# A change to a kernel

A Trainium2 kernel in raw Bass. Each change is traced through the code before it is run; then its result is given, and at the end why.

## The inputs

From the reference program:

~~~python
D_MODEL = 1024
BATCH = 1
SEQ = 256
DEPTH = 4
N_MIXERS = 3
N_FOX_LAYERS = (DEPTH + 2) // 3
N_HGRN_LAYERS = (DEPTH + 1) // 3
N_CONV_LAYERS = DEPTH // 3
FOX_HEADS = 16
FOX_HEAD_DIM = D_MODEL // FOX_HEADS
FOX_BLOCK = 128
FOX_IN_WIDTH = 3 * D_MODEL + FOX_HEADS
FORGET_BIAS_INIT = 1.0
HGRN_EXPAND = 128
HGRN_HEADS = D_MODEL // HGRN_EXPAND
HGRN_KEY_DIM = HGRN_EXPAND
HGRN_VAL_DIM = D_MODEL // HGRN_HEADS
HGRN_KEY_WIDTH = HGRN_HEADS * HGRN_KEY_DIM
HGRN_VAL_WIDTH = HGRN_HEADS * HGRN_VAL_DIM
HGRN_IN_WIDTH = 2 * HGRN_KEY_WIDTH + 2 * HGRN_VAL_WIDTH
HGRN_CHUNK = 64
CONV_WIDTH = 3
N_GROUPS = 4
EXPERTS_PER_GROUP = 8
N_EXPERTS = N_GROUPS * EXPERTS_PER_GROUP
TOP_K = 2
EXPERT_DIM = 256
DEEPNORM_ALPHA = (2 * DEPTH) ** 0.25
DEEPNORM_BETA = (8 * DEPTH) ** -0.25
LN_EPS = 1e-5
RMS_EPS = 1e-6
kernel_name = 'hybrid_fox_hgrn2_shortconv_hmoe_deepnorm'
_drawn_inputs = setup_inputs
def setup_inputs(seed: int = 0) -> dict:
    key = jax.random.key(seed)
    ks = jax.random.split(key, 22)
    d = D_MODEL
    return {
        'x': _normal(ks[0], (BATCH, SEQ, d), 1.0),
        'ln_mix_g': 1.0 + _normal(ks[1], (DEPTH, d), 0.02),
        'ln_mix_b': _normal(ks[2], (DEPTH, d), 0.02),
        'ln_ffn_g': 1.0 + _normal(ks[3], (DEPTH, d), 0.02),
        'ln_ffn_b': _normal(ks[4], (DEPTH, d), 0.02),
        'fox_w_in': _normal(ks[5], (N_FOX_LAYERS, d, FOX_IN_WIDTH), d ** -0.5),
        'fox_b_f': FORGET_BIAS_INIT + _normal(ks[6], (N_FOX_LAYERS, FOX_HEADS), 0.1),
        'fox_w_out': _normal(ks[7], (N_FOX_LAYERS, d, d), d ** -0.5 * DEEPNORM_BETA),
        'hgrn_w_in': _normal(ks[8], (N_HGRN_LAYERS, d, HGRN_IN_WIDTH), d ** -0.5),
        'hgrn_lb_logits': _normal(ks[9], (DEPTH, HGRN_KEY_WIDTH), 0.1),
        'hgrn_norm_g': 1.0 + _normal(ks[10], (N_HGRN_LAYERS, HGRN_VAL_DIM), 0.02),
        'hgrn_w_out': _normal(ks[11], (N_HGRN_LAYERS, HGRN_VAL_WIDTH, d), HGRN_VAL_WIDTH ** -0.5 * DEEPNORM_BETA),
        'conv_w_in': _normal(ks[12], (N_CONV_LAYERS, d, 3 * d), d ** -0.5),
        'conv_w': _normal(ks[13], (N_CONV_LAYERS, CONV_WIDTH, d), CONV_WIDTH ** -0.5),
        'conv_w_out': _normal(ks[14], (N_CONV_LAYERS, d, d), d ** -0.5 * DEEPNORM_BETA),
        'moe_w_group': _normal(ks[15], (DEPTH, d, N_GROUPS), d ** -0.5),
        'moe_b_group': _normal(ks[16], (DEPTH, N_GROUPS), 0.01),
        'moe_w_expert': _normal(ks[17], (DEPTH, d, N_EXPERTS), d ** -0.5),
        'moe_b_expert': _normal(ks[18], (DEPTH, N_EXPERTS), 0.01),
        'moe_w_gate': _normal(ks[19], (DEPTH, N_EXPERTS, d, EXPERT_DIM), d ** -0.5),
        'moe_w_up': _normal(ks[20], (DEPTH, N_EXPERTS, d, EXPERT_DIM), d ** -0.5),
        'moe_w_down': _normal(ks[21], (DEPTH, N_EXPERTS, EXPERT_DIM, d), EXPERT_DIM ** -0.5 * DEEPNORM_BETA),
    }
def setup_inputs(seed=0):
    import zlib
    import numpy as np
    out = dict(_drawn_inputs(seed))
    spreads = {}
    factors = {'fox_b_f': 3.877,
     'hgrn_lb_logits': 6.402,
     'hgrn_norm_g': 7.12,
     'moe_b_group': 8.0,
     'moe_b_expert': 8.0}
    for name, (base, spread) in spreads.items():
        noise = np.random.default_rng([zlib.crc32(name.encode()), seed]).standard_normal(out[name].shape)
        drawn = base * np.exp(spread * noise) if base else spread * noise
        out[name] = __import__('jax').numpy.asarray(drawn.astype(out[name].dtype))
    for name, factor in factors.items():
        out[name] = (out[name] * factor).astype(out[name].dtype)
    return out
~~~

## The kernel

This version passes the check below. Parts that the changes do not touch are left out, as marked.

~~~python
import math
from contextlib import ExitStack
import numpy as np
import concourse.bass as bass
from concourse import mybir
F32 = mybir.dt.float32
I32 = mybir.dt.int32
ACT = mybir.ActivationFunctionType
ALU = mybir.AluOpType
AX = mybir.AxisListType.X
P = 128
D = 1024
KD = D // P
T = 256
TC = T // P
DEPTH = 4
HEADS, HD = 16, 64
# ... lines 18 to 22 left out
FC = ED // P
HB = 512
NH = D // HB
# ... lines 26 to 70 left out
NM = NL - DIRECT
def constants():
# ... lines 73 to 82 left out
    for m in LEVELS:
# ... lines 84 to 86 left out
        earlier = (j < mid) & (i > j) & (i < mid)
        spans.append(later | earlier)
        masks.append((block_i == block_j) & (i < mid) & (j >= mid))
# ... lines 90 to 96 left out
    return np.concatenate([np.asarray(a, np.float32) for a in parts.values()], 1), at
CONST, CONST_AT = constants()
EARLY_AT = 6160
# ... lines 100 to 117 stand in the diff
    def rot(n, base=0):
# ... lines 119 to 127 stand in the diff
        if kind == 0:
            for name, drainer in (("q", "A"), ("k", "V")):
                for m in range(4):
                    f.add((name, l, m), rot(8), drainer)
                if name == "q":
                    f.add(("f", l), rot(8), "V")
            f.add(("cum", l), rot(8), "V")
            for h in range(NH):
                for c in range(TC):
                    f.add(("v", l, h, c), rot(8), "A")
            for h in range(HEADS + 3):
                if h < HEADS:
                    f.add(("S", l, h), rot(8), "V")
# ... lines 141 to 188 left out
FILLS = plan()
def build(nc, a, out):
    with ExitStack() as ctx:
        def sb(name, shape, dt=F32):
            return ctx.enter_context(nc.sbuf_tensor(name, shape, dt))
        def sem(name):
            return ctx.enter_context(nc.semaphore(name))
        ring = sb("ring", [P, RING, UNIT])
        x = sb("x", [P, TC, D])
        xT = sb("xT", [P, KD, T])
        affine_t = sb("affine_t", [P, 2 * DEPTH, 2, KD])
# ... lines 200 to 207 left out
        psum = ctx.enter_context(nc.psum_tensor("psum", [P, 8, HB], F32))
# ... lines 209 to 211 left out
        ln_eps = table("eps")
# ... lines 213 to 267 left out
        mv = region(small, 24, [TC, 2])
        ve = region(small, 28, [TC])
        lnv = region(small, 30, [TC])
        rstd = region(small, 32, [TC])
        nt = region(small, 34, [TC])
        nmr = region(small, 36, [TC])
# ... lines 274 to 302 left out
        x_in = [sem(f"x_in{c}") for c in range(TC)]
# ... lines 304 to 307 left out
        bank_filled = sem("bank_filled")
        drained_by = {"A": sem("drained_act"), "V": sem("drained_dve")}
        x_ready, z_ready = [sem(f"x_ready{c}") for c in range(TC)], sem("z_ready")
        nmr_ready, last_ready = sem("nmr_ready"), sem("last_ready")
        var_ready, seed_ready = sem("var_ready"), sem("seed_ready")
# ... lines 313 to 330 left out
        out_written = sem("out_written")
        def spare(sems):
# ... lines 333 to 340 stand in the diff
            return unit_in[SLOT_OF[unit]], 16 * NTH[unit]
        def slot(*unit):
# ... lines 343 to 346 left out
        def mix_used(l, m):
# ... lines 348 to 351 left out
            if name in "vig" or (kind == 1 and name == "f"):
                return filled((("fg" if name == "f" else name), l, m % 2, TC - 1))
            return filled((name, l, 2 * (m % 2) + 1))
# ... lines 355 to 425 left out
        def _(pool):
# ... lines 427 to 439 left out
            pool.dma_start(affine_t[:].rearrange("p j g k -> p (j g k)"), a["affine"]).then_inc(affine_in, 16)
            for l in range(DEPTH):
                kind, j = KINDS[l], KINDS[:l].count(KINDS[l])
                if kind == 0:
                    if l:
                        pool.wait_ge(x_ready[1], 4 * l - 2)
# ... lines 446 to 450 left out
                if l:
                    pool.wait_ge(*filled(("logits", l - 1)))
                pool.dma_start(w_router[:, :, 0:NG], a["moe_w_group"][l].rearrange("(k p) c -> p k c", p=P)).then_inc(w_r_in, 16)
                pool.dma_start(w_router[:, :, NG:], a["moe_w_expert"][l].rearrange("(k p) c -> p k c", p=P)).then_inc(w_r_in, 16)
                if l:
                    pool.wait_ge(x_ready[1], 4 * l)
                if kind == 0:
                    nc.gpsimd.memset(qa[64:66, :, :], 1.0).then_inc(ones_set, 1)
                    pool.wait_ge(*drained(("f", l)))
                    nc.gpsimd.memset(ka[64:66, :, :], 1.0).then_inc(ones_set, 1)
                    pool.wait_ge(ones_set, 2 * (j + 1))
                    pool.wait_ge(*drained(("cum", l)))
                    pool.dma_start(qa[65:66, :, :], cum[0:HEADS, 0:1, :]).then_inc(cum_in, 16)
                    pool.dma_start(ka[64:65, :, :], cum[0:HEADS, 1:2, :]).then_inc(cum_in, 16)
                elif kind == 1:
                    for h in range(HH):
                        pool.wait_ge(*drained(("E", l, h, TC - 1, 1)))
                        for i, m in enumerate(LEVELS):
# ... lines 469 to 477 left out
        def _(pe):
            for s in (first["hT_filled"], more["hT_filled"], more["unit_used"], more["combined"]):
                pe.sem_inc(s, FREE)
            pe.wait_ge(const_in, 16)
# ... lines 482 to 488 stand in the diff
            def transposes(key, parts):
                free(key)
# ... lines 491 to 508 stand in the diff
                for m in range(2):
                    key = (name, l, m0 + m)
                    free(key)
                    for s in range(2):
                        if (l, n) == (0, 0) and 2 * m + s:
                            pe.wait_ge(part_in[2 * m + s - 1], 16)
                        for k in range(KD):
# ... lines 516 to 518 left out
                            last = nc.tensor.matmul(bank(key, T, s * T), w[:, 2 * m + s, k, :], xT[:, k, :],
                                                    start=(k == 0), stop=(k == KD - 1))
                    last.then_inc(bank_filled, 1)
            def tokens_unit(l, n, name, h):
                pe.wait_ge(*landed("mix", l, n))
                w = slot("mix", l, n).rearrange("p (k c) -> p k c", k=KD)
                for c in range(TC):
                    key = (name, l, h, c)
                    free(key)
                    for k in range(KD):
                        if n == 0:
                            wait_xT(2 * l - 1, c, k)
                        last = nc.tensor.matmul(bank(key), xT[:, k, c * P:(c + 1) * P], w[:, k, :],
                                                start=(k == 0), stop=(k == KD - 1))
                    last.then_inc(bank_filled, 1)
            def residual(chunks=range(TC)):
                for c in chunks:
                    for k in range(KD):
                        nc.tensor.matmul(psum[:, 4 + NH * c + k // 4, k % 4 * P:(k % 4 + 1) * P], xT[:, k, c * P:(c + 1) * P], alpha_i,
                                         start=(k % 4 == 0), stop=False, skip_group_check=True)
            def output_projection(l, lhs):
                for h in range(NH):
                    n = IN_UNITS[KINDS[l]] + h
                    pe.wait_ge(*landed("mix", l, n))
# ... lines 543 to 548 stand in the diff
                            last.then_inc(z_ready, 1)
                    if h == 0:
                        last.then_inc(half_ready, 1)
            def o_transposes(l, ready):
                for c in range(TC):
                    pe.wait_ge(*ready(c))
                    for half in range(2):
                        transposes(("oT", l, c, half),
                                   [o_sb[:, c, (4 * half + i) * P:(4 * half + i + 1) * P] for i in range(4)])
            def attention(l, j):
# ... lines 559 to 561 left out
                free(key)
                pe.wait_ge(wf_in, 32 * (j + 1))
                for c in range(TC):
                    for k in range(KD):
                        last = nc.tensor.matmul(bank(key, HEADS, c * HEADS), xT[:, k, c * P:(c + 1) * P], wf[:, k, :],
                                                start=(k == 0), stop=(k == KD - 1))
                last.then_inc(bank_filled, 1)
# ... lines 569 to 576 left out
                nc.tensor.matmul(psum[0:HEADS, FILLS.bank[key], P:T], lf[:, 1, :], tri,
                                 start=False, stop=True).then_inc(bank_filled, 1)
                for m in range(2):
                    tokens_unit(l, 4 + m, "v", m)
                pe.wait_ge(*drained(("q", l, 3)))
                pe.wait_ge(*drained(("k", l, 3)))
                pe.wait_ge(*drained(("v", l, 1, 1)))
                pe.wait_ge(cum_in, 32 * (j + 1))
                for h in range(HEADS + 3):
                    if h < HEADS:
# ... lines 587 to 589 left out
                        nc.tensor.matmul(bank(key, T, P), qa[0:66, h, P:T], ka[0:66, h, :],
                                         start=True, stop=True).then_inc(bank_filled, 1)
                    if 2 <= h < HEADS + 2:
# ... lines 593 to 596 left out
                        for i in range(3):
                            last = nc.tensor.transpose(bank(key, P, i * P), sm[:, g % 3, i * P:(i + 1) * P], ident)
# ... lines 599 to 705 left out
            def gather(sems, n, par, half, to=1):
# ... lines 707 to 709 left out
                for i in range(4):
                    for c in range(TC):
                        xk = x[:, c, (4 * half + i) * P:(4 * half + i + 1) * P]
                        last = nc.tensor.matmul(psum[:, to, i * P:(i + 1) * P], xk, sel[:, par, c, :],
                                                start=(c == 0), stop=(c == TC - 1))
                last.then_inc(sems["gathered"], 1)
            def quad(sems, n, par, slots, ahead, last_quad):
                pe.wait_ge(sems["h_ready"], n + FREE)
                for u in range(GU):
# ... lines 719 to 725 left out
                    for kk in range(KD // GU):
                        k = u * (KD // GU) + kk
                        for e in range(QE):
                            rows = slice(W * e, W * (e + 1))
                            last = nc.tensor.matmul(psum[rows, 0, :].rearrange("p (t f) -> p t f", t=2),
# ... lines 731 to 740 left out
                for c in range(TC):
                    last = nc.tensor.transpose(psum[:, 3, (FC + c) * P:(FC + c + 1) * P], selg[:, par, c, :], ident)
# ... lines 743 to 747 left out
                def down(h):
                    pe.wait_ge(*slots[GU + h][1])
                    w = slots[GU + h][0].rearrange("p (j e c) -> p e j c", e=QE, j=FC)
                    for j in range(FC):
                        if j and h == NH - 1 and last_quad and sems is first:
                            pe.wait_ge(half_in, 16 * (n // NQ + 1))
                        for e in range(QE):
                            rows = slice(W * e, W * (e + 1))
                            last = nc.tensor.matmul(psum[rows, 2 + h, :], hT[:, j, rows], w[:, e, j],
                                                    start=(j == 0), stop=(j == FC - 1))
                    last.then_inc(sems["unit_used"], 1)
                def combine(h):
                    pe.wait_ge(sems[("y0_ready", "y1_ready")[h]], n + (1 + FREE))
                    for c in range(TC):
                        last = nc.tensor.matmul(psum[:, 4 + NH * c + h, :], hT[:, FC + c, :], y_sb[:, h * HB:(h + 1) * HB],
                                                start=False, stop=last_quad, skip_group_check=True)
                        if last_quad and sems is first and h == NH - 1:
                            last.then_inc(z_ready, 1)
                    if last_quad and sems is first and h == 0:
                        last.then_inc(half_ready, 1)
                    return last
                if last_quad:
# ... lines 770 to 772 left out
                    last = combine(1)
                else:
                    for h in range(NH):
                        down(h)
                        last = combine(h)
                if sems is more:
                    last.then_inc(more["combined"], 1)
# ... lines 780 to 785 left out
            def experts_more(l, runs):
                with pe.Fori(0, NW - 1) as w:
                    with pe.Fori(0, NQ) as q:
                        n = runs * MORE + w * NQ + q
# ... lines 790 to 796 stand in the diff
                    attention(l, KINDS[:l].count(0))
                elif KINDS[l] == 1:
                    hgrn(l)
# ... lines 800 to 817 stand in the diff
                nc.tensor.matmul(bank(key, NE), strict, picked[:, 0, :], start=True, stop=True)
                nc.tensor.matmul(bank(key, 2 * NE, NE), ones, picked[:, 0, :].unsqueeze(1).to_broadcast([P, 2, NE]),
                                 start=True, stop=False)
                nc.tensor.matmul(bank(key, NE, NE), strict, picked[:, 1, :], start=False, stop=False)
                nc.tensor.matmul(bank(key, NE, 2 * NE), ones, picked[:, 1, :], start=False, stop=True).then_inc(bank_filled, 1)
                keep_busy(1, FILLS.bank["logits", l])
                free(("moe banks", l))
                experts(l)
                runs = more_path(pe, l, runs, experts_more)
# ... lines 827 to 833 stand in the diff
            def step(ins):
                steps[0] += 1
                ins.then_inc(act_step, 1)
                act.wait_ge(act_step, steps[0])
            def drain(key, dst, src, func=ACT.Copy, **kw):
                act.wait_ge(*filled(key))
# ... lines 840 to 855 stand in the diff
                    drain(key, oT[:, 0:4, c * P:(c + 1) * P], bank(key).rearrange("p (k t) -> p k t", k=4))
            def inverse_roots(of, mid, to, ready, n, done, **kw):
# ... lines 858 to 875 stand in the diff
                step(nc.scalar.activation(lf_t, lf_t, ACT.Exp, scale=-1.0))
                nc.scalar.preload_act_table_set("natural_log")
                nc.scalar.activation(lf_t, lf_t, ACT.Ln, bias=1.0).then_inc(lfe_ready, 1)
                nc.scalar.preload_act_table_set("natural_log_exp_and_others")
                for m in range(4):
                    key = ("q", l, m)
                    act.wait_ge(*filled(key))
                    for s in range(2):
                        ins = nc.scalar.activation(qa[0:HD, 4 * m + s:4 * m + s + 3:2, :],
                                                   psum[HD * s:HD * (s + 1), FILLS.bank[key], :].rearrange("p (m t) -> p m t", m=2),
                                                   ACT.Copy, scale=HD ** -0.5)
                    ins.then_inc(drained_by["A"], 1)
# ... lines 888 to 890 left out
                for h in range(NH):
                    for c in range(TC):
                        drain(("v", l, h, c), v_sb[:, c, h * HB:(h + 1) * HB], bank(("v", l, h, c)))
                for h in range(HEADS + 2):
                    if h >= 2:
                        drain(("PT", l, h - 2), pT[:, h % 2, :], bank(("PT", l, h - 2), 3 * P))
                    if h < HEADS:
                        act.wait_ge(nmax_ready, j * HEADS + h + 1)
                        for c in range(TC):
                            cols = slice(0, P) if c == 0 else slice(P, 3 * P)
                            e = sm[:, h % 3, cols]
                            ins = nc.scalar.activation(e, e, ACT.Exp, scale=-1.0,
                                                       bias=nmax[:, h % 3, c:c + 1], accum_out=psums[:, h, c:c + 1])
                        ins.then_inc(p_ready, 1)
                o_drains(l)
            def hgrn(l):
                for h in range(NH):
                    for s, name in enumerate(("lb", "omlb")):
                        drain((name, l, h), lbs[:, s, h * HB:(h + 1) * HB], bank((name, l, h)))
                for h in range(NH):
                    for c in range(TC):
                        drain(("fg", l, h, c), fg[:, c, h * HB:(h + 1) * HB], bank(("fg", l, h, c)), ACT.Sigmoid)
                nc.scalar.preload_act_table_set("natural_log")
                for m in range(4):
                    drain(("q", l, m), qT[:, 2 * m:2 * m + 2, :], bank(("q", l, m)).rearrange("p (m t) -> p m t", m=2))
# ... lines 916 to 927 left out
                for h in range(HH + 2):
# ... lines 929 to 936 left out
                    if h >= 2:
# ... lines 938 to 940 left out
                        for c in range(TC):
                            ins = nc.scalar.activation(square[:, c, :], bank(("pv", l, g), P, c * P), ACT.Square,
                                                       accum_out=ssq[:, c, g:g + 1])
                        ins.then_inc(ssq_ready, 1)
                inverse_roots(ssq, ssq_t, rms, ssqe_ready, 1, rms_seed)
                o_drains(l)
            def convolution(l):
                act.wait_ge(pad_set, 1)
                for name, to in (("b", bT), ("c", zT[:, :, CW - 1:PADT])):
                    for m in range(4):
                        drain((name, l, m), to[:, 2 * m:2 * m + 2, :], bank((name, l, m)).rearrange("p (m t) -> p m t", m=2))
            def tokens(l, sems, n, par, half, at=1):
                act.wait_ge(sems["gathered"], n * 2 + half + 1)
                for i in range(4):
                    ins = scaled(2 * l, 4 * half + i, xw[:, par, 4 * half + i, :], psum[:, at, i * P:(i + 1) * P])
                ins.then_inc(sems["xw_ready"], 1)
            def quad(l, sems, n, par, ahead):
                act.wait_ge(sems["unit_used"], n * QU + (GU + spare(sems)))
                nc.scalar.activation(silu_g, psum[:, 0, 0:ED], ACT.Silu).then_inc(sems["silu_ready"], 1)
# ... lines 960 to 963 left out
                nc.scalar.activation(y_sb[:, HB:D], psum[:, 3, :], ACT.Copy).then_inc(sems["y1_ready"], 1)
# ... lines 965 to 979 left out
            act.wait_ge(affine_in, 16)
            for sems in (first, more):
# ... lines 982 to 988 stand in the diff
            runs = 0
            for l in range(DEPTH):
                if KINDS[l] == 0:
                    attention(l, KINDS[:l].count(0))
                elif KINDS[l] == 1:
# ... lines 994 to 1009 stand in the diff
            steps = [0]
            def step(ins):
                steps[0] += 1
                ins.then_inc(dve_step, 1)
# ... lines 1014 to 1032 stand in the diff
                    dve.wait_ge(*filled(key))
                    v.tensor_copy(oT[:, 4:8, c * P:(c + 1) * P],
                                  bank(key).rearrange("p (k t) -> p k t", k=4)).then_inc(drained_by["V"], 1)
# ... lines 1036 to 1040 left out
            def norm(j):
                z = [[psum[:, 4 + NH * c + h, :] for h in range(NH)] for c in range(TC)]
                def statistics(c):
                    dve.wait_ge(z_ready, TC * j + c + 1)
                    step(v.bn_stats(stats[:, c, 1, :], z[c][1]))
                    v.bn_aggr(mv[:, c, :], stats[:, c, :, :]).then_inc(var_ready, 1)
                    dve.wait_ge(var_ready, TC * j + c + 1)
                def root(c):
                    dve.wait_ge(seed_ready, TC * j + c + 1)
                    y, var, tmp = rstd[:, c:c + 1], mv[:, c, 1:2], nt[:, c:c + 1]
                    step(v.scalar_tensor_tensor(out=tmp, in0=var, scalar=LN_EPS, in1=y, op0=ALU.add, op1=ALU.mult))
                    step(v.scalar_tensor_tensor(out=tmp, in0=tmp, scalar=-0.5, in1=y, op0=ALU.mult, op1=ALU.mult))
                    step(v.scalar_tensor_tensor(out=y, in0=tmp, scalar=1.5, in1=y, op0=ALU.add, op1=ALU.mult))
# ... lines 1054 to 1061 stand in the diff
                for c in range(TC):
                    v.bn_stats(stats[:, c, 0, :], z[c][0])
                if j == 2 * DEPTH - 1:
                    dve.wait_ge(last_in, 32)
                    for c in range(TC):
                        statistics(c)
                        for h in range(NH):
                            ins = v.scalar_tensor_tensor(out=x[:, c, h * HB:(h + 1) * HB], in0=z[c][h], scalar=mv[:, c, 0:1],
                                                         in1=affine[:, 0, h * HB:(h + 1) * HB], op0=ALU.subtract, op1=ALU.mult)
                        step(ins)
                        root(c)
                        for h in range(NH):
                            xh = x[:, c, h * HB:(h + 1) * HB]
                            v.scalar_tensor_tensor(out=xh, in0=xh, scalar=rstd[:, c:c + 1], in1=affine[:, 1, h * HB:(h + 1) * HB],
                                                   op0=ALU.mult, op1=ALU.add).then_inc(last_ready, 1)
                elif j % 2:
                    statistics(0)
                    statistics(1)
                    root(0)
# ... lines 1081 to 1093 stand in the diff
                dve.wait_ge(*filled(key))
                v.tensor_tensor(lf_z, bank(key, TC * HEADS).rearrange("p (c h) -> p c h", c=TC),
                                bf.unsqueeze(1).to_broadcast([P, TC, HEADS]), ALU.add).then_inc(drained_by["V"], 1)
                dve.wait_ge(*drained(key))
# ... lines 1098 to 1101 left out
                for m in range(4):
                    key = ("k", l, m)
                    dve.wait_ge(*filled(key))
                    for s in range(2):
                        ins = v.tensor_copy(ka[0:HD, 4 * m + s:4 * m + s + 3:2, :],
                                            psum[HD * s:HD * (s + 1), FILLS.bank[key], :].rearrange("p (m t) -> p m t", m=2))
                    ins.then_inc(drained_by["V"], 1)
                key = ("cum", l)
                dve.wait_ge(*filled(key))
                c16 = psum[0:HEADS, FILLS.bank[key], 0:T]
                v.tensor_copy(cum[0:HEADS, 0, :], c16)
                v.tensor_scalar(cum[0:HEADS, 1, :], c16, -1.0, None, ALU.mult).then_inc(drained_by["V"], 1)
                if l == 0:
                    lower_bounds()
                for h in range(HEADS + 3):
                    if h < HEADS:
                        key = ("S", l, h)
                        dve.wait_ge(*filled(key))
                        if h >= 3:
                            dve.wait_ge(*filled(("PT", l, h - 3)))
                        s = sm[:, h % 3, :]
                        v.tensor_tensor(s, causal, bank(key, 3 * P), ALU.subtract).then_inc(drained_by["V"], 1)
                        dve.wait_ge(*drained(key))
                        v.tensor_reduce(nmax[:, h % 3, 0:1], s[:, 0:P], AX, ALU.min)
                        v.tensor_reduce(nmax[:, h % 3, 1:2], s[:, P:3 * P], AX, ALU.min).then_inc(nmax_ready, 1)
                    if h >= 3:
# ... lines 1128 to 1131 left out
                        dve.wait_ge(*filled(key))
                        for c in range(TC):
                            ins = v.tensor_scalar(o_sb[:, c, g * HD:(g + 1) * HD], bank(key, HD, c * P + (g % 2) * HD),
# ... lines 1135 to 1149 left out
            def hgrn(l):
# ... lines 1151 to 1167 left out
                for h in range(HH + 2):
# ... lines 1169 to 1176 left out
                    if 1 <= h <= HH:
                        g = h - 1
                        for c in range(TC):
# ... lines 1180 to 1186 left out
                            ins = v.tensor_tensor(masked[:, NM - 1, :], bank(("dg", l, g), P, c * P), ident, ALU.mult)
# ... lines 1188 to 1212 left out
            def convolution(l):
                dve.wait_ge(taps_in, 16 * CW)
                dve.wait_ge(pad_set, 1)
                for m in range(4):
# ... lines 1217 to 1224 left out
                    for w in range(CW):
                        for k in (2 * m, 2 * m + 1):
# ... lines 1227 to 1229 left out
                            else:
                                ins = v.scalar_tensor_tensor(out=yT[:, k, :], in0=z, scalar=tap, in1=yT[:, k, :],
# ... lines 1232 to 1234 left out
            def first_best(*searches):
                for part in range(5):
                    for of, n, largest, at, ranks, onehot in searches:
                        if part == 0:
                            ins = v.tensor_reduce(largest, of, AX, ALU.max)
                        elif part == 1:
                            ins = v.tensor_tensor(ranks, of, over(largest, n), ALU.is_equal)
                        elif part == 2:
                            back = rev[:, 0:n].unsqueeze(1).unsqueeze(1).to_broadcast([P, TC, of.shape[2], n])
                            ins = v.tensor_tensor(ranks, ranks, back, ALU.mult)
                        elif part == 3:
                            ins = v.tensor_reduce(at, ranks, AX, ALU.max)
                        else:
                            ins = v.tensor_tensor(onehot, ranks, over(at, n), ALU.is_equal)
# ... lines 1249 to 1288 left out
            def select(sems, n, e0, par, between=None):
                if sems is first:
# ... lines 1291 to 1300 left out
            def quad(sems, n, ahead):
# ... lines 1302 to 1304 left out
                v.tensor_tensor(h_sb, silu_g, psum[:, 0, ED:2 * ED], ALU.mult).then_inc(sems["h_ready"], 1)
                dve.wait_ge(sems["hT_filled"], n + (1 + FREE))
                v.tensor_copy(hT, psum[:, 3, :].rearrange("p (i s) -> p i s", i=FC + TC)).then_inc(sems["hT_ready"], 1)
                dve.wait_ge(sems["unit_used"], n * QU + (GU + 1 + spare(sems)))
                v.tensor_copy(y_sb[:, 0:HB], psum[:, 2, :]).then_inc(sems["y0_ready"], 1)
# ... lines 1310 to 1326 left out
                        dve.wait_ge(more["combined"], n + FREE)
                        select(more, n, q * QE, 0)
                        quad(more, n, None)
# ... lines 1330 to 1336 stand in the diff
                if KINDS[l] == 0:
                    attention(l, KINDS[:l].count(0))
                elif KINDS[l] == 1:
                    hgrn(l)
# ... lines 1341 to 1354 stand in the diff
    units = np.empty((PACKED, P, UNIT), np.float32)
    w_in = {0: inputs["fox_w_in"], 1: inputs["hgrn_w_in"], 2: inputs["conv_w_in"]}
    w_out = {0: inputs["fox_w_out"], 1: inputs["hgrn_w_out"], 2: inputs["conv_w_out"]}
    for l in range(DEPTH):
        kind, j = KINDS[l], KINDS[:l].count(KINDS[l])
        for m in range(MIX_UNITS[kind]):
            if m < IN_UNITS[kind]:
                w, col = w_in[kind][j], (HGRN_ORDER[m] if kind == 1 else m) * HB
            else:
                w, col = w_out[kind][j], (m - IN_UNITS[kind]) * HB
            if m in WEIGHTS_FIRST[kind]:
                units[MIX_AT[l] + m].reshape(P, HB // P, KD, P)[:] = w[:, col:col + HB].reshape(KD, P, HB // P, P).transpose(1, 2, 0, 3)
# ... lines 1367 to 1369 left out
        both = moe[:, :GU].reshape(NQ, GU, P, 2, QE, KD // GU, ED)
# ... lines 1371 to 1392 left out
~~~

## The check

Each version is built for the chip and then run in the instruction-level simulator with its race detector on. The run must end, and the outputs must be finite and agree with the reference within bounds. A version can fail by a data race, a semaphore race, a deadlock, NaN or inf, wrong values, a read of memory that it has not written, or a refusal by the build. The simulator fills memory that was never written with NaN and refuses most reads of bytes that still belong to an earlier tile. The race detector takes semaphore waits and drains, with what follows from them, as order. Queue order serves between TensorE's matmuls and transposes, except in the row-tile case below; on another engine it does not order a compute instruction's write after an earlier compute instruction's read, whatever the distance. It also counts as data races, when nothing orders them, two engines on one PSUM bank and 32-partition quadrant, reads included; two matmuls from different row tiles of one tiling mode into one bank and quadrant; and two Pool instructions in which different Q7 cores both read or both write the same 16 partitions, the cores being counted from each operand's start partition. A wait on an engine's compute instruction covers its earlier compute instructions. Most reads of SBUF or PSUM bytes last written under another tensor's name are refused, padding included.

## Change 1, to the kernel above

~~~diff
--- before.py
+++ after.py
@@ -100,18 +100,23 @@
 O_AT = EARLY_AT + UNIT
 class Fills:
     def __init__(self):
-        self.no, self.bank, self.drainer, self.count = {}, {}, {}, {}
+        self.no, self.bank, self.drains = {}, {}, {}
         self.of = {"A": 0, "V": 0}
         self.user, self.before = {}, {}
-    def add(self, key, bank, drainer):
+    def add(self, key, bank, drainers):
         self.no[key] = len(self.no) + 1
-        self.bank[key], self.drainer[key] = bank, drainer
-        self.of[drainer] += 1
-        self.count[key] = self.of[drainer]
+        self.bank[key], self.drains[key] = bank, []
+        for d in drainers:
+            self.of[d] += 1
+            self.drains[key].append((d, self.of[d]))
         self.before[key] = self.user.get(bank)
         self.user[bank] = key
     def mark(self, name, banks):
         self.before[name] = [self.user[b] for b in banks if b in self.user]
+def X_ORDER(j):
+    return [(c, half) for half in range(2) for c in range(TC)] if j >= 0 and j % 2 else [(c, half) for c in range(TC) for half in range(2)]
+def X_DRAINS(j, c):
+    return "AV"[c] if j < 0 else ("AA", "VV")[c] if j % 2 else "AV"
 def plan():
     f = Fills()
     turn = [0]
@@ -119,9 +124,8 @@
         turn[0] += 1
         return base + turn[0] % n
     def transposed_x(j):
-        for c in range(TC):
-            for half in range(2):
-                f.add(("xT", j, c, half), rot(4), "AV"[c])
+        for c, half in X_ORDER(j):
+            f.add(("xT", j, c, half), rot(4), X_DRAINS(j, c))
     transposed_x(-1)
     for l in range(DEPTH):
         kind = KINDS[l]
@@ -333,8 +337,11 @@
             return FREE if sems is more else 0
         def filled(key):
             return bank_filled, FILLS.no[key]
-        def drained(key):
-            return drained_by[FILLS.drainer[key]], FILLS.count[key]
+        def drained(key, part=-1):
+            engine, count = FILLS.drains[key][part]
+            return drained_by[engine], count
+        def nmr_count(j, c):
+            return 3 * (j // 2) + (c + 1 if j % 2 == 0 else TC + 1)
         def bank(key, n=HB, at=0):
             return psum[:, FILLS.bank[key], at:at + n]
         def landed(*unit):
@@ -482,7 +489,8 @@
             def free(key):
                 before = FILLS.before[key]
                 for b in before if isinstance(before, list) else [before] if before else []:
-                    pe.wait_ge(*drained(b))
+                    for part in range(len(FILLS.drains[b])):
+                        pe.wait_ge(*drained(b, part))
             def keep_busy(n, bank_no):
                 for _ in range(n):
                     nc.tensor.matmul(psum[:, bank_no, :], ident, const[:, 0:HB], start=True, stop=True)
@@ -491,18 +499,16 @@
                 for i, t in enumerate(parts):
                     last = nc.tensor.transpose(bank(key, P, i * P), t, ident)
                 last.then_inc(bank_filled, 1)
-            def x_transposes(j, chunks=range(TC)):
-                for c in chunks:
-                    if j < 0:
-                        pe.wait_ge(x_in[c], 16)
-                    for half in range(2):
-                        if j >= 0:
-                            pe.wait_ge(x_ready[c], 2 * j + half + 1)
-                        transposes(("xT", j, c, half), [x[:, c, (4 * half + i) * P:(4 * half + i + 1) * P] for i in range(4)])
-            def wait_xT(j, c, k=None):
-                if k is None or k % (KD // 2) == 0:
-                    for half in range(2) if k is None else [k // (KD // 2)]:
-                        pe.wait_ge(*drained(("xT", j, c, half)))
+            def x_transposes(j, c, half):
+                if j < 0:
+                    pe.wait_ge(x_in[c], 16)
+                else:
+                    pe.wait_ge(x_ready[c], 2 * j + (2 if c and j % 2 == 0 else half + 1))
+                transposes(("xT", j, c, half), [x[:, c, (4 * half + i) * P:(4 * half + i + 1) * P] for i in range(4)])
+            def wait_xT(j, c, k):
+                half, i = divmod(k, KD // 2)
+                if i % 2 == 0 and (j >= 0 or i == 0):
+                    pe.wait_ge(*drained(("xT", j, c, half), i // 2))
             def weights_unit(l, n, name, m0):
                 pe.wait_ge(*landed("mix", l, n))
                 w = slot("mix", l, n).rearrange("p (s k c) -> p s k c", s=HB // P, k=KD)
@@ -543,6 +549,8 @@
                     w = slot("mix", l, n).rearrange("p (k c) -> p k c", k=KD)
                     for c in range(TC):
                         for k in range(KD):
+                            if (h, c) == (NH - 1, TC - 1) and k >= KD - 3 and k < KD - 1:
+                                x_transposes(2 * l, 0, k - (KD - 3))
                             last = nc.tensor.matmul(psum[:, 4 + NH * c + h, :], lhs[:, k, c * P:(c + 1) * P], w[:, k, :],
                                                     start=False, stop=(k == KD - 1), skip_group_check=True)
                         if h == NH - 1:
@@ -790,7 +798,8 @@
                         gather(more, n, 0, 0)
                         gather(more, n, 0, 1)
                         quad(more, n, 0, [(ring[:, u, :], (more_in[u], n * 16 + 16)) for u in range(QU)], False, True)
-            x_transposes(-1)
+            for c, half in X_ORDER(-1):
+                x_transposes(-1, c, half)
             runs = 0
             for l in range(DEPTH):
                 if KINDS[l] == 0:
@@ -800,18 +809,18 @@
                 else:
                     convolution(l)
                 pe.wait_ge(w_r_in, 32 * (l + 1))
-                x_transposes(2 * l, [0])
-                free(("xT", 2 * l, 1, 0))
-                keep_busy(1, FILLS.bank["xT", 2 * l, 1, 0])
-                x_transposes(2 * l, [1])
                 free(("logits", l))
                 for c in range(TC):
+                    if c:
+                        for half in range(2):
+                            x_transposes(2 * l, c, half)
                     for k in range(KD):
                         wait_xT(2 * l, c, k)
                         last = nc.tensor.matmul(bank(("logits", l), NG + NE, c * 64), xT[:, k, c * P:(c + 1) * P],
                                                 w_router[:, k, :], start=(k == 0), stop=(k == KD - 1))
-                last.then_inc(bank_filled, 1)
-                residual()
+                    if c == TC - 1:
+                        last.then_inc(bank_filled, 1)
+                    residual([c])
                 key = ("rank", l)
                 free(key)
                 pe.wait_ge(picked_ready, l + 1)
@@ -827,7 +836,8 @@
                 if l < DEPTH - 1:
                     free(("xT", 2 * l + 1, 0, 0))
                     keep_busy(3, FILLS.bank["xT", 2 * l + 1, 0, 0])
-                    x_transposes(2 * l + 1)
+                    for c, half in X_ORDER(2 * l + 1):
+                        x_transposes(2 * l + 1, c, half)
         @block.scalar
         def _(act):
             steps = [0]
@@ -840,16 +850,19 @@
                 nc.scalar.activation(dst, src, func, **kw).then_inc(drained_by["A"], 1)
             def scaled(j, k, dst, src):
                 return nc.scalar.activation(dst, src, ACT.Identity, scale=affine_t[:, j, 0, k:k + 1], bias=affine_t[:, j, 1, k:k + 1])
-            def x_drains(j):
-                for half in range(2):
-                    key = ("xT", j, 0, half)
-                    if j < 0:
-                        drain(key, xT[:, 4 * half:4 * half + 4, 0:P], bank(key).rearrange("p (k t) -> p k t", k=4))
-                        continue
-                    act.wait_ge(*filled(key))
-                    for i in range(4):
-                        ins = scaled(j, 4 * half + i, xT[:, 4 * half + i, 0:P], bank(key, P, i * P))
-                    ins.then_inc(drained_by["A"], 1)
+            def x_drains(j, chunks):
+                for c in chunks:
+                    for half in range(2):
+                        key = ("xT", j, c, half)
+                        if j < 0:
+                            drain(key, xT[:, 4 * half:4 * half + 4, 0:P], bank(key).rearrange("p (k t) -> p k t", k=4))
+                            continue
+                        act.wait_ge(*filled(key))
+                        for part, engine in enumerate(X_DRAINS(j, c)):
+                            if engine == "A":
+                                for i in (2 * part, 2 * part + 1):
+                                    ins = scaled(j, 4 * half + i, xT[:, 4 * half + i, c * P:(c + 1) * P], bank(key, P, i * P))
+                                ins.then_inc(drained_by["A"], 1)
             def o_drains(l):
                 for c in range(TC):
                     key = ("oT", l, c, 0)
@@ -858,18 +871,26 @@
                 act.wait_ge(ready, n)
                 step(nc.scalar.activation(mid, of, ACT.Ln, **kw))
                 nc.scalar.activation(to, mid, ACT.Exp, scale=-0.5).then_inc(done, 1)
+            def root(j, c):
+                inverse_roots(mv[:, c, 1:2], lnv[:, c:c + 1], rstd[:, c:c + 1], var_ready, TC * j + c + 1, seed_ready, bias=ln_eps)
+            def normalised(j, c, halves):
+                act.wait_ge(nmr_ready, nmr_count(j, c))
+                for h in halves:
+                    nc.scalar.activation(x[:, c, h * HB:(h + 1) * HB], psum[:, 4 + NH * c + h, :], ACT.Identity,
+                                         scale=rstd[:, c:c + 1], bias=nmr[:, c:c + 1]).then_inc(x_ready[c], 1)
+            def norm_in_turn(j):
+                root(j, 0)
+                normalised(j, 0, range(NH))
+                x_drains(j, [0])
+                root(j, 1)
+                normalised(j, 1, [0])
+                x_drains(j, [1])
             def norm(j):
-                def normalised(c):
-                    act.wait_ge(nmr_ready, j + 1)
-                    for h in range(NH):
-                        nc.scalar.activation(x[:, c, h * HB:(h + 1) * HB], psum[:, 4 + NH * c + h, :], ACT.Identity,
-                                             scale=rstd[:, c:c + 1], bias=nmr[:, c:c + 1]).then_inc(x_ready[c], 1)
                 for c in range(TC):
-                    inverse_roots(mv[:, c, 1:2], lnv[:, c:c + 1], rstd[:, c:c + 1], var_ready, TC * j + c + 1, seed_ready, bias=ln_eps)
-                    if c == 0 and j % 2 == 0:
-                        normalised(0)
-                if j % 2 and j < 2 * DEPTH - 1:
-                    normalised(0)
+                    root(j, c)
+                if j < 2 * DEPTH - 1:
+                    normalised(j, 0, range(NH))
+                    x_drains(j, [0])
             def attention(l, j):
                 act.wait_ge(lfz_ready, j + 1)
                 step(nc.scalar.activation(lf_t, lf_z, ACT.Abs))
@@ -982,7 +1003,7 @@
                 act.sem_inc(sems["xw_ready"], FREE)
                 act.sem_inc(sems["y1_ready"], FREE)
             nc.scalar.preload_act_table_set("natural_log_exp_and_others")
-            x_drains(-1)
+            x_drains(-1, [0])
             act.wait_ge(part_in[-1], 16)
             tables = CONST_AT["ident"][0]
             act.dma_start(const[:, 0:tables], a["const"][:, 0:tables]).then_inc(tables_in, 16)
@@ -994,16 +1015,13 @@
                     hgrn(l)
                 else:
                     convolution(l)
-                norm(2 * l)
-                x_drains(2 * l)
+                norm_in_turn(2 * l)
                 act.wait_ge(dge_ready, l + 1)
                 nc.scalar.activation(ege, dge, ACT.Exp).then_inc(ege_ready, 1)
                 experts(l)
                 runs = more_path(act, l, runs, experts_more)
                 nc.scalar.preload_act_table_set("natural_log_exp_and_others")
                 norm(2 * l + 1)
-                if l < DEPTH - 1:
-                    x_drains(2 * l + 1)
         @block.vector
         def _(dve):
             v = nc.vector
@@ -1014,19 +1032,21 @@
                 dve.wait_ge(dve_step, steps[0])
             def over(t, n):
                 return t.unsqueeze(len(t.shape)).to_broadcast([*t.shape, n])
-            def x_drains(j):
-                for half in range(2):
-                    key = ("xT", j, 1, half)
-                    dve.wait_ge(*filled(key))
-                    if j < 0:
-                        v.tensor_copy(xT[:, 4 * half:4 * half + 4, P:T],
-                                      bank(key).rearrange("p (k t) -> p k t", k=4)).then_inc(drained_by["V"], 1)
-                        continue
-                    for i in range(4):
-                        k = 4 * half + i
-                        ins = v.tensor_scalar(xT[:, k, P:T], bank(key, P, i * P), affine_t[:, j, 0, k:k + 1],
-                                              affine_t[:, j, 1, k:k + 1], ALU.mult, ALU.add)
-                    ins.then_inc(drained_by["V"], 1)
+            def x_drains(j, chunks):
+                for c in chunks:
+                    for half in range(2):
+                        key = ("xT", j, c, half)
+                        dve.wait_ge(*filled(key))
+                        if j < 0:
+                            v.tensor_copy(xT[:, 4 * half:4 * half + 4, P:T],
+                                          bank(key).rearrange("p (k t) -> p k t", k=4)).then_inc(drained_by["V"], 1)
+                            continue
+                        for part, engine in enumerate(X_DRAINS(j, c)):
+                            if engine == "V":
+                                for k in (4 * half + 2 * part, 4 * half + 2 * part + 1):
+                                    ins = v.tensor_scalar(xT[:, k, c * P:(c + 1) * P], bank(key, P, k % 4 * P), affine_t[:, j, 0, k:k + 1],
+                                                          affine_t[:, j, 1, k:k + 1], ALU.mult, ALU.add)
+                                ins.then_inc(drained_by["V"], 1)
             def o_drains(l):
                 for c in range(TC):
                     key = ("oT", l, c, 1)
@@ -1054,8 +1074,8 @@
                 def shift(c):
                     v.scalar_tensor_tensor(out=nmr[:, c:c + 1], in0=mv[:, c, 0:1], scalar=-1.0, in1=rstd[:, c:c + 1],
                                            op0=ALU.mult, op1=ALU.mult).then_inc(nmr_ready, 1)
-                def normalised(c):
-                    for h in range(NH):
+                def normalised(c, halves=range(NH)):
+                    for h in halves:
                         v.tensor_scalar(x[:, c, h * HB:(h + 1) * HB], z[c][h], mv[:, c, 0:1], rstd[:, c:c + 1],
                                         ALU.subtract, ALU.mult).then_inc(x_ready[c], 1)
                 dve.wait_ge(half_ready, j + 1)
@@ -1081,13 +1101,18 @@
                     shift(0)
                     root(1)
                     normalised(1)
+                    if j < 2 * DEPTH - 1:
+                        x_drains(j, [1])
                 else:
                     statistics(0)
                     root(0)
                     shift(0)
+                    x_drains(j, [0])
                     statistics(1)
                     root(1)
-                    normalised(1)
+                    shift(1)
+                    normalised(1, [1])
+                    x_drains(j, [1])
             def attention(l, j):
                 key = ("f", l)
                 dve.wait_ge(wf_in, 32 * (j + 1))
@@ -1330,7 +1355,7 @@
             for sems in (first, more):
                 dve.sem_inc(sems["h_ready"], FREE)
                 dve.sem_inc(sems["y0_ready"], FREE)
-            x_drains(-1)
+            x_drains(-1, [1])
             dve.wait_ge(affine_in, 16)
             runs = 0
             for l in range(DEPTH):
@@ -1341,14 +1366,11 @@
                 else:
                     convolution(l)
                 norm(2 * l)
-                x_drains(2 * l)
                 router(l)
                 experts(l)
                 runs = more_path(dve, l, runs, experts_more)
                 dve.wait_ge(more["combined"], runs * MORE + FREE)
                 norm(2 * l + 1)
-                if l < DEPTH - 1:
-                    x_drains(2 * l + 1)
 INS = ["x", "ln_ffn_g", "ln_ffn_b", "fox_b_f", "hgrn_lb_logits", "hgrn_norm_g", "conv_w",
        "moe_w_group", "moe_b_group", "moe_w_expert", "moe_b_expert"]
 def packed(inputs):
~~~

### Trace

1. The diff, hunk by hunk.
- `Fills`: `drainer`/`count` become `drains[key]`, a list of (engine, count) pairs. `X_ORDER` and `X_DRAINS` are new.
- `transposed_x`: fills of banks `rot(4)`, in `X_ORDER`, drained by `X_DRAINS`.
- `drained(key, part)` and `nmr_count` touch semaphores `drained_by` and `nmr_ready`.
- `free` waits for every part. `x_transposes` takes one (c, half). `wait_xT` waits per pair of k.
- `output_projection`: two transposes of chunk 0 enter before k = 5 and k = 6 of the last (h, c).
- PE layer body: chunk 1 transposes come between router chunks, `residual([c])` runs per chunk, and one `keep_busy` is gone.
- ACT: `x_drains(j, chunks)`, `root`, `normalised` with halves, `norm_in_turn`.
- DVE: the same drains, a `shift(1)` and `normalised(1, [1])` on even norms, and drains moved into `norm`.

2. Counts of `nmr_ready`. Even norms do `shift(0)` and `shift(1)`, odd ones only `shift(0)`; j = 7 does neither. After j = 0 the value is 2, after j = 1 it is 3, after j = 2 it is 5, after j = 3 it is 6. `3 * (j // 2) + (c + 1 if j % 2 == 0 else TC + 1)` gives 1, 2 for j = 0, 3 for j = 1, 4, 5 for j = 2, 6 for j = 3. The counts agree, and all increments come from DVE in order.

3. Counts of `x_ready[1]`. For even j, ACT adds one (half 0, bank 6) and DVE adds one (half 1, bank 7), in no fixed order. Does a wait pass on the wrong one? `2 * j + (2 if c and j % 2 == 0 else half + 1)` waits for 2j + 2, so both must have arrived. Pool's `4 * l - 2` is 2(2l-2)+2 and `4 * l` is 2(2l-1)+2, both full counts. Odd j is DVE alone, in order. No wait can be met by a mixed subset.

4. Deadlock through the early transposes? At l = 0, (h, c) = (1, 1), k = 5, PE waits `x_ready[0]` ≥ 1 and at k = 6 ≥ 2. These come from ACT `normalised(0, 0, range(NH))`, which needs `nmr_ready` ≥ 1, thus DVE `root(0)`, thus `seed_ready` from ACT `root(0, 0)`, thus `var_ready` ≥ 1, thus `z_ready` ≥ 1. That last is the increment after (h, c) = (1, 0), issued earlier on PE. `half_ready` was given at h = 0. ACT then waits for fills of ("xT", 0, 0, ·), which PE issues before its last matmuls of chunk 1; DVE likewise before `statistics(1)`. PE then finishes k = 7 and gives `z_ready` 2. No cycle in these lines.

5. Order of fills on `bank_filled`. For j = 0 PE issues (0,0), (0,1), then (1,0), (1,1) inside the router loop, then the logits increment. The plan has the same order for xT. The bank of ("logits", l) is in lines left out; if it is the next `rot(4)` it is the bank of ("xT", 2l, 0, 0), whose drains precede. That cannot be settled from the printed text. For odd j the order (0,0), (1,0), (0,1), (1,1) is the same on both sides.

6. Drain counts. For even j, `X_DRAINS` yields "AV", so each key adds one to A and one to V. ACT executes (0,0), (0,1), (1,0), (1,1), one increment per key; DVE the same. For odd j and c = 0, "AA" gives two A increments per key, issued after k pairs (0,1) and (2,3); `wait_xT` part `i // 2` picks them at i = 0 and i = 2. For j = -1 there is one part, and `i == 0` limits the wait to part 0. The counts hold.

7. Which banks do the split drains read? For even j, each key ("xT", j, c, half) is one bank: four transposes at `bank(key, P, i * P)`, 4 × 128 fp32 = 2 KiB, all 128 partitions. ACT's lines: `act.wait_ge(*filled(key))`, then for part 0, i in (0, 1), `scaled(... bank(key, P, i * P))`. DVE's lines: `dve.wait_ge(*filled(key))`, then for part 1, k in (2, 3) at half 0, `v.tensor_scalar(xT[:, k, ...], bank(key, P, k % 4 * P), ...)`. The columns are disjoint, 0:256 against 256:512, but bank and quadrants are the same.

Is there an order between them? On ACT the predecessors at j = 0, c = 0 are `normalised(0, 0, range(NH))`; on DVE, `shift(0)`. Both engines then wait on the same `bank_filled` value and nothing else. ACT's `drained_by["A"]` increment is awaited by PE in `free` and `wait_xT`, not by DVE before its `tensor_scalar`; `drained_by["V"]` is not awaited by ACT. DVE next waits `z_ready` ≥ 2 in `statistics(1)`, which comes from PE after its own reads. So the two reads of one bank stay unordered. The Trainium skill's PSUM page states that ScalarE-read with VectorE-read on one bank and quadrant raises `PSUM_COLLISION`, at disjoint columns too; the check counts reads included. This is a bank conflict, at l = 0, norm 0, half 0, and again for half 1 and chunk 1.

8. Does the old version share this form? It drained chunk 0 by ACT alone and chunk 1 by DVE alone, with separate banks per key; the new odd norms and j = -1 keep that. Only the even "AV" split is new.

9. Remaining places. `normalised(1, [0])` on ACT reads bank 6 while DVE reads bank 7: different banks. DVE's earlier `bn_stats` of bank 6 precedes `shift(1)`, which ACT awaits through `nmr_ready`.
`residual([0])` starts banks 4 and 5 after `wait_xT(2l, 0, k)` for all k, and those drains follow the `x_ready[0]` readers of banks 4 and 5; closed. `residual([1])` follows chunk 1's drains, behind `x_ready[1]` ≥ 2j + 2; closed.
Writing `xT[:, :, 0:P]` during the last two projection matmuls touches `xT`, its own tensor; `lhs` is passed from lines left out, but earlier PE reads of `xT` precede `z_ready`.
Operands are legal: [P,1] scale and bias from SBUF, one PSUM tensor input.

10. Ranking. Semaphore counts and waits close where the lines are printed, and no certain hang precedes the split drain. The unordered ACT and DVE reads of one xT bank at the first even norm depend on no timing, since no wait links the two. The forecast is a data race by PSUM bank conflict, met first in layer 0's mixer norm.

Verdict before the run: it fails with a data race (chance of passing: 4 in 100).

### Result

The version failed with a data race.

~~~text
PsumBankConflict: PSUM bank conflict (core 0): Activation READ(psum) and the earlier DVE READ(psum) both use PSUM bank 3, partitions 0-31, and nothing orders them: the earlier instruction is DVE instruction #130 and engine Activation is only synchronized with DVE instructions through #128.
Prior Instruction I-8439 : DVE TensorScalarPtr out=[dt.float32@xT_set+768:[[2048, 128], [1, 128]]] in=[dt.float32@psum_set+1920:[[4096, 128], [1, 128]], dt.float32@affine_t_set+3:[[128, 128], [1, 1]], dt.float32@affine_t_set+11:[[128, 128], [1, 1]]] op0=AluOpType.mult reverse0=False op1=AluOpType.add reverse1=False apply_transpose=False is_tensor_scalar_addr=False is_scalar_tensor_tensor=False is_tensor_tensor_scan=False negate_second_output=False  update:S[drained_dve]++1
Current Instruction I-7073 : ACT Activation wait:S[bank_filled]>=71 out=[dt.float32@xT_set:[[2048, 128], [1, 128]]] in=[dt.float32@psum_set+1536:[[4096, 128], [1, 128]], dt.float32@affine_t_set+8:[[128, 128], [1, 1]], dt.float32@affine_t_set:[[128, 128], [1, 1]], 0] func=ActivationFunctionType.Identity 
~~~

## Trying a fix

Step 7 found it: in norm 0, DVE instruction #130 (`psum` +1920) and the Activation waiting `bank_filled` >= 71 (+1536) read bank 3 unordered, Activation knowing DVE only through #128. The "AV" line set it off; choosing the engine by half gives each bank one reader and keeps the split.

~~~diff
--- before.py
+++ after.py
@@ -116,6 +116,6 @@
 def X_ORDER(j):
     return [(c, half) for half in range(2) for c in range(TC)] if j >= 0 and j % 2 else [(c, half) for c in range(TC) for half in range(2)]
-def X_DRAINS(j, c):
-    return "AV"[c] if j < 0 else ("AA", "VV")[c] if j % 2 else "AV"
+def X_DRAINS(j, c, half):
+    return "AV"[c] if j < 0 else ("AA", "VV")[c if j % 2 else half]
 def plan():
     f = Fills()
@@ -126,5 +126,5 @@
     def transposed_x(j):
         for c, half in X_ORDER(j):
-            f.add(("xT", j, c, half), rot(4), X_DRAINS(j, c))
+            f.add(("xT", j, c, half), rot(4), X_DRAINS(j, c, half))
     transposed_x(-1)
     for l in range(DEPTH):
@@ -859,5 +859,5 @@
                             continue
                         act.wait_ge(*filled(key))
-                        for part, engine in enumerate(X_DRAINS(j, c)):
+                        for part, engine in enumerate(X_DRAINS(j, c, half)):
                             if engine == "A":
                                 for i in (2 * part, 2 * part + 1):
@@ -1042,5 +1042,5 @@
                                           bank(key).rearrange("p (k t) -> p k t", k=4)).then_inc(drained_by["V"], 1)
                             continue
-                        for part, engine in enumerate(X_DRAINS(j, c)):
+                        for part, engine in enumerate(X_DRAINS(j, c, half)):
                             if engine == "V":
                                 for k in (4 * half + 2 * part, 4 * half + 2 * part + 1):
~~~

On even norms ACT alone reads the half 0 bank and DVE alone the half 1 bank, and `rot(4)` gives the two halves different banks. Each key now adds two counts to one engine, in the order that engine executes, and `free` and `wait_xT` take the same list. The remaining risk is a hidden fault in left-out lines, such as the bank of `logits`, whose first matmuls now come before the chunk 1 transposes. Chance of passing: 77 in 100.

The patched version passed the check.

The run confirms one reading engine per `xT` fill on even norms; the patched version was not run on a chip. The patch cures the fault. It gives up two engines sharing one half, while each chunk stays split between them. Each engine still waits for fills of keys that it does not drain, order that the patched program no longer needs. The `logits` bank stands in left-out lines, so the pass settles it for the check only.

## Why change 1 failed

The deciding rule is the checker's: two engines on one PSUM bank and quadrant need an order between them, reads included, and disjoint columns do not help. A shared fill count orders both readers after PE, but not against each other.

Before the change each xT key had one drainer, ACT for chunk 0 and DVE for chunk 1, so no xT bank had two readers after one fill.

If the two reads overlap in time on trn2, `PSUM_COLLISION` is raised and the values read can be wrong.

The trace in hindsight. Step 7 decided it: one key is one bank, both engines wait on the same `bank_filled` value, and no wait links the two reads. Steps 8 and 10 placed it rightly, in the even "AV" split and at the first even norm.

Step 9 undercounts in one place: the transposes of half 0 come before k = 5, so drains into `xT` can run beside the last three projection matmuls, not two; its argument is unchanged.

Step 5 left the bank of the logits key open, since its plan lines are left out, and step 9 leaned on an unseen `lhs` for the writes to `xT`. The patched version keeps those transposes and their order, so its pass suggests, for the check alone, that neither was a fault.

To carry over. When a change splits the draining of one PSUM fill between ScalarE and VectorE, check that each bank and quadrant has one reading engine at a time or a wait between the two; disjoint columns and a shared fill semaphore give no such order.
